# A change to a kernel

A Trainium2 kernel in raw Bass. Each change is traced through the code before it is run; then its result is given, and at the end why.

## The inputs

From the reference program:

~~~python
D_MODEL = 1024
BATCH = 1
SEQ = 512
DEPTH = 1
N_SUBLAYERS = 3
N_MOD = 3
D_FF = 2816
FFN_RES = 0.5
MLA_HEADS = 8
MLA_Q_LORA = 256
MLA_KV_LORA = 128
MLA_NOPE = 64
MLA_ROPE = 32
MLA_V = 64
MLA_THETA = 10000.0
Q_BLOCK = 128
DIL_PATTERNS = ((128, 1), (512, 4), (2048, 16))
N_DIL_GROUPS = 3
DIL_HEADS_PER_GROUP = 4
DIL_HEAD_DIM = 64
ROPE_THETA = 500000.0
ROPE_PART = DIL_HEAD_DIM // 4
DIL_QKV = 3 * N_DIL_GROUPS * DIL_HEADS_PER_GROUP * DIL_HEAD_DIM
IN_SPLITS = (MLA_Q_LORA, MLA_KV_LORA, MLA_ROPE, DIL_QKV, D_MODEL, D_MODEL)
D_IN = MLA_Q_LORA + MLA_KV_LORA + MLA_ROPE + DIL_QKV + 2 * D_MODEL
NORM_EPS = 1e-6
NEG_INF = -1e30
kernel_name = 'hybrid_mla_dilated_macaron_block'
_drawn_inputs = setup_inputs
def setup_inputs(seed: int = 0) -> dict:
    key = jax.random.key(seed)
    keys = jax.random.split(key, 25)
    f32 = jnp.float32
    def dense(k, shape, gain=1.0):
        return jax.random.normal(k, (DEPTH,) + shape, f32) * (gain * shape[0] ** -0.5)
    def gain_vec(k, dim):
        return 1.0 + 0.1 * jax.random.normal(k, (DEPTH, dim), f32)
    x = jax.random.normal(keys[0], (BATCH, SEQ, D_MODEL), f32)
    c = jax.random.normal(keys[1], (BATCH, D_MODEL), f32)
    positions = (jax.random.randint(keys[2], (BATCH, 1), 0, 2048, dtype=jnp.int32)
                 + jnp.arange(SEQ, dtype=jnp.int32)[None, :]).astype(jnp.int32)
    n_ada = N_SUBLAYERS * N_MOD * D_MODEL
    return {
        'x': x,
        'c': c,
        'positions': positions,
        'w_ada': dense(keys[3], (D_MODEL, n_ada), 0.5),
        'b_ada': 0.02 * jax.random.normal(keys[4], (DEPTH, n_ada), f32),
        'g_pre_ff1': gain_vec(keys[5], D_MODEL),
        'w_gate1': dense(keys[6], (D_MODEL, D_FF)),
        'w_up1': dense(keys[7], (D_MODEL, D_FF)),
        'w_down1': dense(keys[8], (D_FF, D_MODEL)),
        'g_post_ff1': gain_vec(keys[9], D_MODEL),
        'g_pre_mix': gain_vec(keys[10], D_MODEL),
        'w_in': dense(keys[11], (D_MODEL, D_IN)),
        'g_cq': gain_vec(keys[12], MLA_Q_LORA),
        'w_uq': dense(keys[13], (MLA_Q_LORA, MLA_HEADS * (MLA_NOPE + MLA_ROPE))),
        'g_ckv': gain_vec(keys[14], MLA_KV_LORA),
        'w_ukv': dense(keys[15], (MLA_KV_LORA, MLA_HEADS * (MLA_NOPE + MLA_V))),
        'w_o_mla': dense(keys[16], (MLA_HEADS * MLA_V, D_MODEL)),
        'w_o_dil': dense(keys[17], (DIL_HEADS_PER_GROUP * DIL_HEAD_DIM, D_MODEL)),
        'w_out': dense(keys[18], (D_MODEL, D_MODEL)),
        'g_post_mix': gain_vec(keys[19], D_MODEL),
        'g_pre_ff2': gain_vec(keys[20], D_MODEL),
        'w_gate2': dense(keys[21], (D_MODEL, D_FF)),
        'w_up2': dense(keys[22], (D_MODEL, D_FF)),
        'w_down2': dense(keys[23], (D_FF, D_MODEL)),
        'g_post_ff2': gain_vec(keys[24], D_MODEL),
    }
def setup_inputs(seed=0):
    import zlib
    import numpy as np
    out = dict(_drawn_inputs(seed))
    spreads = {}
    factors = {'g_post_ff1': 3.525, 'g_cq': 6.63, 'g_pre_ff2': 2.951, 'g_post_ff2': 3.625}
    for name, (base, spread) in spreads.items():
        noise = np.random.default_rng([zlib.crc32(name.encode()), seed]).standard_normal(out[name].shape)
        drawn = base * np.exp(spread * noise) if base else spread * noise
        out[name] = __import__('jax').numpy.asarray(drawn.astype(out[name].dtype))
    for name, factor in factors.items():
        out[name] = (out[name] * factor).astype(out[name].dtype)
    return out
~~~

## The kernel

This version passes the check below. Parts that the changes do not touch are left out, as marked.

~~~python
import math
from contextlib import ExitStack
import numpy as np
import concourse.bass as bass
from concourse import mybir
F32 = mybir.dt.float32
F32R = mybir.dt.float32r
I32 = mybir.dt.int32
ALU = mybir.AluOpType
ACT = mybir.ActivationFunctionType
AXIS = mybir.AxisListType
P = 128
# ... lines 13 to 16 left out
        self.engine, self.sem, self.n = engine, sem, 0
# ... lines 18 to 22 left out
def encoder_block(nc, ins, out):
    D = ins["x"].shape[2]
    T = ins["x"].shape[1]
    FF = ins["w_gate1"].shape[2]
    KD, KT, KF = D // P, T // P, FF // P
    QL = ins["g_cq"].shape[1]
    KVL = ins["g_ckv"].shape[1]
    NOPE, ROPE, VD = 64, 32, 64
    HM = ins["w_uq"].shape[2] // (NOPE + ROPE)
    HE = NOPE + ROPE
    MLA_SCALE = float(HE) ** -0.5
    G, HG, E = 3, 4, 64
    GW = HG * E
    DIL_SCALE = float(E) ** -0.5
    RP = E // 4
# ... lines 38 to 40 left out
    MM, MP = ROPE // 2, RP // 2
    DIL = 4
# ... lines 43 to 46 left out
    N_KV = N_LAT + KD // 2
# ... lines 48 to 50 left out
    N_V12 = N_D12 + KD
    N_MRG = N_V12 + KD // 2
    MRG = 11
    N_OUT = N_MRG + 2 * MRG
    N_GU2 = N_OUT + 2 * KD
    N_DN2 = N_GU2 + 2 * KF
# ... lines 57 to 63 stand in the diff
    DN_COUNT = (0, 2 * KF, 2 * KF + 2 * KD)
    Y_BANK = ((0, 4), (4, 0), (0, 4))
    def y_bank(d, t):
# ... lines 67 to 73 left out
    with ExitStack() as ctx:
        def sem(name):
            return ctx.enter_context(nc.semaphore(name))
        def sb(scope, name, shape, dt=F32):
            return scope.enter_context(nc.sbuf_tensor(name, shape, dt))
        dil_nm = sb(ctx, "dil_nm", [P, 2, 2, KT, 2])
        dil_z = sb(ctx, "dil_z", [P, 2, 2, KT, 2])
        x = sb(ctx, "x_resid", [P, KT, D])
        w_raw = sb(ctx, "w_raw", [P, RING, 1024])
        w_hi = sb(ctx, "w_hi", [P, RING, 1024], F32R)
        w_lo = sb(ctx, "w_lo", [P, RING, 1024], F32R)
# ... lines 85 to 92 stand in the diff
        RB_N = RB_CKV + 1
        col_a = sb(ctx, "col_a", [P, RA_N])
        col_b = sb(ctx, "col_b", [P, RB_N])
        cond = sb(ctx, "cond", [P, KD])
        ada_col = sb(ctx, "ada_col", [P, 9, KD])
        scale_col = sb(ctx, "scale_col", [P, 3, KD])
        gate_col = sb(ctx, "gate_col", [P, 3, KD])
        stat = sb(ctx, "stat", [P, 160])
        neg_half = sb(ctx, "neg_half", [P, 2])
# ... lines 102 to 113 stand in the diff
            u12 = sb(s, "u12", [P, 2, T])
            u0 = sb(s, "u0", [P, 2, T])
        with ExitStack() as s:
            q_nat = sb(s, "q_nat", [P, KT, HM * HE])
# ... lines 118 to 121 left out
            mq_hi = sb(s, "mq_hi", [P, 2, T], F32R)
            mq_lo = sb(s, "mq_lo", [P, 2, T], F32R)
# ... lines 124 to 136 left out
        with ExitStack() as s:
            qk12 = sb(s, "qk12", [P, KT, 2, 2 * GW])
            dq_hi = sb(s, "dq_hi", [P, 2, T], F32R)
            dq_lo = sb(s, "dq_lo", [P, 2, T], F32R)
            kz_hi = sb(s, "kz_hi", [P, 2, 2, T], F32R)
            kz_lo = sb(s, "kz_lo", [P, 2, 2, T], F32R)
            dpt_hi = sb(s, "dpt_hi", [P, KT, T], F32R)
# ... lines 144 to 156 stand in the diff
            upd = sb(s, "upd", [P, D])
            xn = sb(s, "xn", [P, D])
            h32 = sb(s, "h32", [P, 2, KD, P])
            a_hi = sb(s, "a_hi", [P, RING, 256], F32R)
            a_lo = sb(s, "a_lo", [P, RING, 256], F32R)
            with ExitStack() as s2:
                a_buf = sb(s2, "a_buf", [P, KF * T])
# ... lines 164 to 169 stand in the diff
                sg_b = sb(s2, "sg_b", [P, KT, T])
                mix_max = sb(s2, "mix_max", [P, T])
                mix = sb(s2, "mix", [P, 2, 4, T])
# ... lines 173 to 177 left out
        ps = ctx.enter_context(nc.psum_tensor("ps", [P, 8, 512], F32))
# ... lines 179 to 194 left out
        w_used = sem("w_used")
# ... lines 196 to 222 left out
        v12_half = sem("v12_half")
# ... lines 224 to 247 left out
        pv12_used = sem("pv12_used")
# ... lines 249 to 253 left out
        m_qk_hi = sem("m_qk_hi")
        m_qk_ready = sem("m_qk_ready")
# ... lines 256 to 267 left out
        d12_copied = sem("d12_copied")
        d12_rotated = sem("d12_rotated")
        v12_hi_ready = sem("v12_hi_ready")
        v12_ready = sem("v12_ready")
        kz_clear = sem("kz_clear")
        d_turned = sem("d_turned")
        d_qk_hi = sem("d_qk_hi")
        d_qk_ready = sem("d_qk_ready")
        d_scores = sem("d_scores")
        d_max = sem("d_max")
# ... lines 278 to 280 left out
        d_pt_ready = sem("d_pt_ready")
        pv0_used = sem("pv0_used")
        u_copied = sem("u_copied")
# ... lines 284 to 302 left out
        MU = HM * KT
        D_UNITS = [("local", p, a, t) for p in range(2) for a in range(2) for t in range(KT)] \
            + [("strided", p, 0, r) for p in range(2) for r in range(KT)]
        N_LOCAL = 4 * KT
        def chunks(t):
# ... lines 308 to 315 stand in the diff
        def w_shape(n):
            if N_LAT <= n < N_KV:
# ... lines 318 to 327 left out
        def pt_bank(v):
            kind, _, _, t = D_UNITS[v]
            if kind == "local":
                return ps[:, 5 + v % 2, 0:len(chunks(t)) * P].rearrange("p (c n) -> p c n", n=P)
            return ps[:, 5 + v % 2, :]
        def pt_free(v):
# ... lines 334 to 340 stand in the diff
        @block.sync
        def _(sp):
# ... lines 343 to 528 left out
        def _(act):
            own = Steps(act, act_own)
            copy, square = ACT.Copy, ACT.Square
# ... lines 532 to 541 left out
            def split_to(n):
                while split[0] <= min(n, N_END - 1):
                    split_block(split[0], split[0])
                    split[0] += 1
# ... lines 546 to 682 left out
            act.activation(col_a[:, :], ps[:, 0, 0:RA_N], copy).then_inc(cols_ready, 1)
# ... lines 684 to 688 left out
            act.activation(col_b[:, :], ps[:, 1, 0:RB_N], copy).then_inc(cols_ready, 1)
# ... lines 690 to 697 left out
            act.activation(sin_t[:, :, :], ang[:, 1, :, :], ACT.Sin).then_inc(trig_ready, 1)
            act.activation(cos_t[:, :, :], ang[:, 2, :, :], ACT.Sin).then_inc(trig_ready, 1)
# ... lines 700 to 702 left out
            def lat_evac(t):
                if t < 2:
                    act.wait_ge(lat_half, 1)
                else:
                    act.wait_ge(w_used, N_LAT + KD // 2)
                act.activation(lat[:, t, :], ps[:, t, 0:LAT], copy).then_inc(lat_copied, 1)
# ... lines 709 to 720 left out
            for z in range(2):
                act.activation(mk_hi[NOPE:HE, z, :].rearrange("p (t n) -> p t n", t=KT),
                               ps[NOPE:HE, 4:8, 3 * P:4 * P], copy).then_inc(krot_hi, 1)
            act.activation(c_hi[:, :, :], c_t[:, :, :], copy).then_inc(c_hi_ready, 1)
            for t in range(KT):
                if t < KT - 1:
                    act.wait_ge(mv_done, t + 1)
                else:
                    act.wait_ge(w_used, N_KV + 1)
                act.activation(mv_hi[:, t, :], ps[:, 4 + t, :], copy).then_inc(mv_hi_ready, 1)
            for t in range(KT):
                if t < KT - 1:
                    act.wait_ge(uq_done, t + 1)
                else:
                    act.wait_ge(w_used, N_UQ + 2)
# ... lines 736 to 753 stand in the diff
                    act.wait_ge(m_pt_done, v + 1)
                    if v >= 4:
# ... lines 756 to 759 left out
                if u < MU:
                    act.wait_ge(m_max, u + 1)
                    if u >= 3:
                        act.wait_ge(m_pt_done, u - 2)
# ... lines 764 to 770 stand in the diff
            split_to(N_D0 + 10)
            act.wait_ge(w_used, N_D0 + KD)
            for t in range(KT):
                act.activation(qk0[:, t, :], ps[:, 2 * t, :], copy).then_inc(d0_copied, 1)
# ... lines 775 to 783 stand in the diff
                if before:
                    act.wait_ge(d_scores, before)
                if i == 0:
                    act.wait_ge(kz_clear, 4)
                parts = [(dq_hi[:, g, :], ps[:, bank, :], DIL_SCALE)]
                parts += [(kz_hi[a * E:a * E + E, g, a, :], ps[a * E:a * E + E, bank + 1, :], 1.0) for a in range(2)]
                for dst, src, scale in parts:
                    if kind == "strided":
                        dst = dst.rearrange("p (r l) -> p r l", r=DIL)
                        src = src.rearrange("p (l r) -> p r l", r=DIL)
                    act.activation(dst, src, copy, scale=scale).then_inc(d_qk_hi, 1)
            def d_exp_unit(v):
                kind, p, a, t = D_UNITS[v]
                s = v % 3
                act.wait_ge(d_max, v + 1)
                if kind == "local":
                    w = len(chunks(t)) * P
                    act.activation(dp[:, s, 0:w], dp[:, s, 0:w], ACT.Exp, bias=dil_nm[:, 0, p, t, a:a + 1],
                                   accum_out=dil_z[:, 0, p, t, a:a + 1]).then_inc(d_exp, 1)
                else:
                    view = dp[:, s, :].rearrange("p (g a n) -> p a g n", g=2, a=2)
                    for b in range(2):
                        act.activation(view[:, b, :, :], view[:, b, :, :], ACT.Exp,
                                       bias=dil_nm[:, 1, p, t, b:b + 1],
                                       accum_out=dil_z[:, 1, p, t, b:b + 1]).then_inc(d_exp, 1)
            def d_pt_high(v):
                act.wait_ge(d_pt_done, v + 1)
                sem_, value = pt_free(v)
                if value:
                    act.wait_ge(sem_, value)
                act.activation(pt_view(dpt_hi, v), pt_bank(v), copy).then_inc(d_pt_hi, 1)
            def u_copy(i):
                if i < 4:
                    act.wait_ge(pv0_used, KT * (i + 1))
                    p, a = i // 2, i % 2
                    act.activation(u0[a * E:a * E + E, p, :], ps[a * E:a * E + E, 7, :], copy).then_inc(u_copied, 1)
                    return
                act.wait_ge(pv12_used, i - 3)
                p, r = (i - 4) // KT, (i - 4) % KT
                for a in range(2):
                    c = r % 2 * 256 + a * P
# ... lines 825 to 857 stand in the diff
                    o, i_ = mix[:, p, j, :], ps[:, 4 * p + j, :]
                    if j >= 2:
                        o = o.rearrange("p (l r) -> p r l", r=DIL)
                        i_ = i_.rearrange("p (r l) -> p r l", r=DIL)
                    act.activation(o, i_, copy).then_inc(mix_copied, 1)
            act.activation(om_hi[:, :, :], o_mla[:, :, :], copy).then_inc(om_hi_ready, 1)
# ... lines 864 to 868 left out
            for hf in range(2):
# ... lines 870 to 881 left out
                act.wait_ge(w_used, n + 4)
# ... lines 883 to 887 left out
                act.wait_ge(w_used, n + 8)
# ... lines 889 to 891 left out
                if hf == 0:
                    act.wait_ge(mixed, 2)
                    act.activation(od_hi[:, :, :], u12[:, :, :], copy).then_inc(od_hi_ready, 1)
# ... lines 895 to 904 left out
        def _(dve):
            own = Steps(dve, dve_own)
            split = [0]
            def split_block(n, s_n):
# ... lines 909 to 911 left out
                hi, lo = (ukv_hi[:, :], ukv_lo[:, :]) if s_n == N_KV else \
                    (w_hi[:, slot, 0:width], w_lo[:, slot, 0:width])
                dve.tensor_tensor(lo, w_raw[:, slot, 0:width], hi.bitcast(F32), ALU.subtract).then_inc(lo_ready, 1)
            def split_to(n):
                while split[0] <= min(n, N_END - 1):
                    split_block(split[0], split[0])
                    split[0] += 1
            def split_a(d, hf, c, s_c):
# ... lines 920 to 922 left out
                dve.tensor_tensor(a_lo[:, slot, :], src[:, bass.ds(c * T + hf * 256, 256)],
                                  a_hi[:, slot, :].bitcast(F32), ALU.subtract).then_inc(a_lo_ready, 1)
            def update(m):
                d, t = m // 4, m % 4
                dve.wait_ge(y_rms, m + 1)
                dve.wait_ge(g_ready, d + 1)
                if m:
                    dve.wait_ge(x_new, m)
                b = y_bank(d, t)
                own.mark(dve.scalar_tensor_tensor(upd[:, :], ps[:, b:b + 2, :].rearrange("p a b -> p (a b)"),
                                                  st_yr[:, m:m + 1], g_row[:, :], ALU.mult, ALU.mult))
                own.settle()
                dve.tensor_tensor(x[:, t, :], x[:, t, :], upd[:, :], ALU.add).then_inc(x_new, 1)
            def norm(m):
# ... lines 937 to 939 left out
                dve.tensor_scalar(xn[:, :], x[:, m % 4, :], st_xr[:, m:m + 1], None, ALU.mult).then_inc(xn_ready, 1)
# ... lines 941 to 951 left out
            def h_low(m):
                t = m % 4
                dve.wait_ge(h_hi_ready, m + 1)
                dve.tensor_tensor(h_lo[:, :, t * P:(t + 1) * P], h32[:, m % 2, :, :],
                                  h_hi[:, :, t * P:(t + 1) * P].bitcast(F32), ALU.subtract).then_inc(h_ready, 1)
            def add_start(v, k):
# ... lines 958 to 963 left out
                else:
                    dve.wait_ge(ada_added, j)
                    dve.scalar_tensor_tensor(acc[:, :], start_slot(j), cond[:, k:k + 1], acc[:, :],
                                             ALU.mult, ALU.add).then_inc(ada_added, 1)
# ... lines 968 to 1105 left out
            dve.scalar_tensor_tensor(scale_col[:, 0, :], ada_col[:, 1, :], 1.0, col_a[:, RA_G:RA_G + KD],
                                     ALU.add, ALU.mult).then_inc(first_scale_ready, 1)
# ... lines 1108 to 1144 left out
            dve.tensor_scalar(ang[:, 2, :, :], ang[:, 3, :, :], math.pi / 2, None, ALU.add).then_inc(sins_ready, 1)
# ... lines 1146 to 1179 left out
            dve.tensor_tensor(k_rot[:, :, NOPE + MM:HE], tmp[2], tmp[3], ALU.add).then_inc(krot_turned, 1)
# ... lines 1181 to 1187 left out
            for z in range(2):
                dve.tensor_tensor(mk_lo[NOPE:HE, z, :].rearrange("p (t n) -> p t n", t=KT),
                                  ps[NOPE:HE, 4:8, 3 * P:4 * P],
                                  mk_hi[NOPE:HE, z, :].rearrange("p (t n) -> p t n", t=KT).bitcast(F32),
                                  ALU.subtract).then_inc(krot_ready, 1)
# ... lines 1193 to 1201 left out
            qv = q_nat[:, :, :].rearrange("p t (h e) -> p t h e", e=HE)
            wide = [P, KT, HM, MM]
            dve.wait_ge(krot_turned, 1)
            rotate(qv[:, :, :, NOPE:NOPE + MM], qv[:, :, :, NOPE + MM:HE],
# ... lines 1206 to 1219 stand in the diff
                    dve.tensor_reduce(mla_nm[:, u:u + 1], ps[:, 2 + u % 3, :], AXIS.X, ALU.max, negate=True)\
                        .then_inc(m_max, 1)
                v = u - 1
                if 0 <= v < MU:
# ... lines 1224 to 1229 left out
                if 0 <= v < MU:
                    dve.wait_ge(m_pt_hi, v + 1)
                    dst = (slice(None), v // 2 % 2, slice(None), slice(v % 2 * P, v % 2 * P + P))
# ... lines 1233 to 1239 stand in the diff
                dve.tensor_tensor(v0_lo[:, t, :], ps[:, 2 * t + 1, 0:GW], v0_hi[:, t, :].bitcast(F32), ALU.subtract)\
                    .then_inc(v0_ready, 1)
            def rotate_dilated(view, t0, nt, heads, signal):
                sh = [P, nt, heads, MP]
                tmp = [rot_d[:, j, 0:nt * heads * MP].rearrange("p (t h e) -> p t h e", t=nt, h=heads)
                       for j in range(4)]
                c = cos_p[:, t0:t0 + nt, :].unsqueeze(2).broadcast_to(sh)
                s = sin_p[:, t0:t0 + nt, :].unsqueeze(2).broadcast_to(sh)
                rotate(view[:, :, :, 0:MP], view[:, :, :, MP:2 * MP], c, s, tmp, signal)
            dve.wait_ge(d0_copied, KT)
            for t in (0, 2):
                if t:
# ... lines 1252 to 1258 stand in the diff
                parts += [(kz_lo[a * E:a * E + E, g, a, :], ps[a * E:a * E + E, bank + 1, :],
                           kz_hi[a * E:a * E + E, g, a, :], False) for a in range(2)]
                dve.wait_ge(d_qk_hi, 3 * (i + 1))
                for dst, src, hi, scaled in parts:
                    if kind == "strided":
                        dst, hi = (y.rearrange("p (r l) -> p r l", r=DIL) for y in (dst, hi))
                        src = src.rearrange("p (l r) -> p r l", r=DIL)
                    if scaled:
                        dve.scalar_tensor_tensor(dst, src, DIL_SCALE, hi.bitcast(F32), ALU.mult, ALU.subtract)\
                            .then_inc(d_qk_ready, 1)
                    else:
                        dve.tensor_tensor(dst, src, hi.bitcast(F32), ALU.subtract).then_inc(d_qk_ready, 1)
            def d_max_unit(v):
# ... lines 1272 to 1276 left out
                if kind == "local":
# ... lines 1278 to 1283 left out
                    dve.tensor_reduce(dil_nm[:, 0, p, t, a:a + 1], dp[:, s, 0:w], AXIS.X, ALU.max, negate=True)\
                        .then_inc(d_max, 1)
                else:
# ... lines 1287 to 1291 left out
                    dve.tensor_reduce(dil_nm[:, 1, p, t, :],
                                      dp[:, s, :].rearrange("p (g a n) -> p a g n", g=2, a=2), AXIS.XY,
                                      ALU.max, negate=True).then_inc(d_max, 1)
            def d_pt_low(v):
                dve.wait_ge(d_pt_hi, v + 1)
                dve.tensor_tensor(pt_view(dpt_lo, v), pt_bank(v), pt_view(dpt_hi, v).bitcast(F32), ALU.subtract)\
# ... lines 1298 to 1335 stand in the diff
                for j, stat_ in enumerate((dil_nm, dil_z)):
                    flat = buf[:, 2 * j:2 * j + 2, :]
                    for s in range(2):
                        dve.tensor_copy(flat[:, s, :].rearrange("p (t a e) -> p t a e", t=KT, a=2, e=E),
                                        stat_[:, s, p, :, :].unsqueeze(3).broadcast_to([P, KT, 2, E]))\
                            .then_inc(mix_wide, 1)
            def mix_scales(p):
# ... lines 1343 to 1347 left out
                dve.tensor_tensor(mix[:, p, 0, :], mix_max[:, :], mix[:, p, 0, :], ALU.subtract).then_inc(mix_diff, 1)
                dve.tensor_tensor(mix[:, p, 2, :], mix_max[:, :], mix[:, p, 2, :], ALU.subtract).then_inc(mix_diff, 1)
            def mix_outputs(p):
                dve.wait_ge(mix_exp, 2 * (p + 1))
                dve.wait_ge(u_copied, 4 + 4 * KT)
# ... lines 1353 to 1363 left out
                dve.tensor_tensor(u12[:, p, :], u12[:, p, :], z12, ALU.mult).then_inc(mixed, 1)
            for hf in range(2):
# ... lines 1366 to 1384 left out
                dve.wait_ge(w_used, n + 10)
                dve.wait_ge(ga_ready, KT * (hf + 1))
                for t in range(KT):
                    dve.tensor_tensor(sg_a[:, t, :], sg_a[:, t, :], ps[:, om + t, :], ALU.mult).then_inc(om_added, 1)
# ... lines 1389 to 1394 left out
                dve.wait_ge(w_used, n + 11)
# ... lines 1396 to 1406 left out
        def _(pe):
            def product(dst, a, b, start, stop, **kw):
                (a_h, a_l), (b_h, b_l) = a, b
                pe.matmul(dst, a_h, b_h, start=start, stop=False, **kw)
                pe.matmul(dst, a_h, b_l, start=False, stop=False, **kw)
                return pe.matmul(dst, a_l, b_h, start=False, stop=stop, **kw)
# ... lines 1413 to 1415 left out
            def w(n, a, b):
                return w_hi[:, n % RING, a:b], w_lo[:, n % RING, a:b]
            def h(k, tokens):
                return h_hi[:, k, tokens], h_lo[:, k, tokens]
            def arrived(n):
                pe.wait_ge(lo_ready, n + 1)
# ... lines 1422 to 1478 left out
            def down(d):
# ... lines 1480 to 1491 left out
                def last_chunks(c0):
                    for t in range(2):
                        for c in (c0, c0 + 1):
# ... lines 1495 to 1501 left out
                            if t:
                                i.then_inc(w_used, 1)
# ... lines 1504 to 1540 left out
            turn(ps[:, 0, 0:RA_N], rows_a[0:RA_N, :]).then_inc(rows_turned, 1)
# ... lines 1542 to 1544 left out
            turn(ps[:, 1, 0:RB_N], rows_b[0:RB_N, :]).then_inc(rows_turned, 1)
# ... lines 1546 to 1554 left out
            for half in range(2):
# ... lines 1556 to 1559 left out
                for b in range(KD // 2):
# ... lines 1561 to 1568 left out
                    if half:
                        i.then_inc(w_used, 1)
                if half == 0:
                    i.then_inc(lat_half, 1)
            for t in range(KT):
# ... lines 1574 to 1578 left out
                turn(ps[0:HE, 4 + t, 3 * P:4 * P], k_rot[:, t, :]).then_inc(lat_turned, 1)
# ... lines 1580 to 1583 left out
            for t in range(KT):
# ... lines 1585 to 1587 left out
                i.then_inc(mv_done if t < KT - 1 else w_used, 1)
            arrived(N_UQ + 1)
            for t in range(KT):
                if t == 2:
                    pe.wait_ge(mv_ready, KT)
                for k in range(2):
# ... lines 1594 to 1596 left out
                    if t == KT - 1:
                        i.then_inc(w_used, 1)
                if t < KT - 1:
                    i.then_inc(uq_done, 1)
            def m_operands(hd):
                if hd == 0:
                    pe.wait_ge(q_rotated, 1)
                else:
                    pe.wait_ge(m_qk_ready, 2 * hd)
                for t in range(KT):
                    turn(ps[0:HE, 0, t * P:(t + 1) * P], q_nat[:, t, hd * HE:(hd + 1) * HE])
                product(ps[:, 1, :], tuple(y[:, hd * P:(hd + 1) * P] for y in (ukv_hi, ukv_lo)),
                        tuple(y[:, 2, :] for y in (c_hi, c_lo)), True, True).then_inc(m_turned, 1)
            def m_values(j):
# ... lines 1611 to 1614 left out
                for c in range(KT):
                    i = product(ps[:, 7, half * 256:half * 256 + 256],
                                tuple(y[:, c, hd // 2 * P:(hd // 2 + 1) * P] for y in (mv_hi, mv_lo)),
# ... lines 1618 to 1624 stand in the diff
                    hd, t = u // KT, u % KT
                    pe.wait_ge(m_qk_ready, 2 * hd + 2)
                    if u >= 3:
                        pe.wait_ge(m_exp, u - 2)
                    product(ps[:, 2 + u % 3, :], tuple(y[0:HE, hd % 2, t * P:(t + 1) * P] for y in (mq_hi, mq_lo)),
                            tuple(y[0:HE, hd % 2, :] for y in (mk_hi, mk_lo)), True, True).then_inc(m_scores, 1)
                v = u - 3
                if 0 <= v < MU:
                    pe.wait_ge(m_normed, v + 1)
                    if v >= 2:
                        pe.wait_ge(m_pt_ready, v - 1)
# ... lines 1636 to 1642 stand in the diff
                n = N_D0 + k
                arrived(n)
                if k == 0:
                    pe.wait_ge(m_out_copied, HM)
# ... lines 1647 to 1650 left out
                i.then_inc(w_used, 1)
            for k in range(KD):
# ... lines 1653 to 1661 left out
                i.then_inc(w_used, 1)
            def d_operands(i):
                kind, g, p, bank, _ = PREP[i]
                if kind == "local":
# ... lines 1666 to 1673 stand in the diff
                            src = qk0[:, t, m * GW + p * P:m * GW + (p + 1) * P]
                        else:
                            src = qk12[:, t, m, g * GW + p * P:g * GW + (p + 1) * P]
                        j = turn(ps[:, bank + m, t * P:(t + 1) * P], src)
                j.then_inc(d_turned, 1)
            def d_scores_unit(v):
# ... lines 1680 to 1685 stand in the diff
                    c = chunks(t)
                    cols = slice(c[0] * P, (c[-1] + 1) * P)
# ... lines 1688 to 1695 stand in the diff
                i.then_inc(d_scores, 1)
            def d_turn_unit(v):
                kind, _, _, t = D_UNITS[v]
                n = len(chunks(t)) if kind == "local" else 4
# ... lines 1700 to 1705 stand in the diff
            def d_values(v):
                kind, p, a, t = D_UNITS[v]
                pe.wait_ge(d_pt_ready, v + 1)
                if kind == "local":
                    for kc in pv0_steps(t):
                        q = chunks(kc)
                        cols = slice(q[0] * P, (q[-1] + 1) * P)
                        if kc == 0 and v >= KT:
                            pe.wait_ge(u_copied, v // KT)
                        product(ps[:, 7, cols], tuple(y[:, kc, p * P:(p + 1) * P] for y in (v0_hi, v0_lo)),
                                tuple(y[:, kc, cols] for y in (dpt_hi, dpt_lo)), kc == 0, kc == KT - 1,
# ... lines 1717 to 1764 stand in the diff
                for j, src in enumerate((0, 2, 1, 3)):
                    for t in range(KT):
# ... lines 1767 to 1775 left out
            for hf in range(2):
                n = N_MRG + hf * MRG
                ga, gb, om, od = M_BANKS[hf]
                for m, bank in ((0, ga), (1, gb)):
# ... lines 1780 to 1785 left out
                    for b in range(KD // 2):
# ... lines 1787 to 1794 left out
                        i.then_inc(w_used, 1)
                pe.wait_ge(ga_ready, KT * (hf + 1))
                pe.wait_ge(om_ready, 1)
                for b in range(2):
# ... lines 1799 to 1804 left out
                    i.then_inc(w_used, 1)
# ... lines 1806 to 1812 left out
                i.then_inc(w_used, 1)
# ... lines 1814 to 1830 left out
~~~

## The check

Each version is built for the chip and then run in the instruction-level simulator with its race detector on. The run must end, and the outputs must be finite and agree with the reference within bounds. A version can fail by a data race, a semaphore race, a deadlock, NaN or inf, wrong values, a read of memory that it has not written, or a refusal by the build. The simulator fills memory that was never written with NaN and refuses most reads of bytes that still belong to an earlier tile.

## Change 1, to the kernel above

~~~diff
--- before.py
+++ after.py
@@ -57,7 +57,7 @@
     N_END = N_DN2 + 2 * KF
     RING = 4
     LEAD = 2
-    TOP_WORDS = 22264
+    TOP_WORDS = 23032
     GU_BASE = (N_GU1, N_GU2)
     DN_BASE = (N_DN1, N_OUT, N_DN2)
     DN_CHUNKS = (KF, KD, KF)
@@ -85,8 +85,6 @@
         h_hi = sb(ctx, "h_hi", [P, KD, T], F32R)
         h_lo = sb(ctx, "h_lo", [P, KD, T], F32R)
         ident = sb(ctx, "ident", [P, P])
-        rows_a = sb(ctx, "rows_a", [P, P])
-        rows_b = sb(ctx, "rows_b", [P, P])
         RA_B, RA_C, RA_G = 0, 9 * KD, 10 * KD
         RA_N = 13 * KD
         RB_GP, RB_CQ, RB_CKV = 0, 3 * KD, 3 * KD + QL // P
@@ -102,12 +100,10 @@
         pos_i = sb(ctx, "pos_i", [P, KT], I32)
         pos_f = sb(ctx, "pos_f", [P, KT])
         inv_freq = sb(ctx, "inv_freq", [P, MM + MP])
-        ang = sb(ctx, "ang", [P, 4, KT, MM + MP])
         cos_t = sb(ctx, "cos_t", [P, KT, MM + MP])
         sin_t = sb(ctx, "sin_t", [P, KT, MM + MP])
         mask0 = sb(ctx, "mask0", [P, 3, P])
         mask12 = sb(ctx, "mask12", [P, 2, P])
-        residue = sb(ctx, "residue", [P, P])
         with ExitStack() as s:
             sb(s, "below_the_top", [P, TOP_WORDS])
             o_mla = sb(s, "o_mla", [P, HM // 2, T])
@@ -144,13 +140,15 @@
             dpt_lo = sb(s, "dpt_lo", [P, KT, T], F32R)
             dp = sb(s, "dil_p", [P, 3, T])
             rot_d = sb(s, "rot_d", [P, 4, 4 * HG * MP])
+            v0_hi = sb(s, "v0_hi", [P, KT, GW], F32R)
+            v0_lo = sb(s, "v0_lo", [P, KT, GW], F32R)
+            v12b_hi = sb(s, "v12b_hi", [P, 2, 2 * GW], F32R)
+            v12b_lo = sb(s, "v12b_lo", [P, 2, 2 * GW], F32R)
             with ExitStack() as s2:
                 qk0 = sb(s2, "qk0", [P, KT, 2 * GW])
-                v0_hi = sb(s2, "v0_hi", [P, KT, GW], F32R)
-                v0_lo = sb(s2, "v0_lo", [P, KT, GW], F32R)
             with ExitStack() as s2:
-                v12_hi = sb(s2, "v12_hi", [P, KT, 2 * GW], F32R)
-                v12_lo = sb(s2, "v12_lo", [P, KT, 2 * GW], F32R)
+                v12a_hi = sb(s2, "v12a_hi", [P, 2, 2 * GW], F32R)
+                v12a_lo = sb(s2, "v12a_lo", [P, 2, 2 * GW], F32R)
         g_row = sb(ctx, "g_row", [P, D])
         with ExitStack() as s:
             junk = sb(s, "junk", [P, D])
@@ -164,6 +162,10 @@
                 silu = sb(s2, "silu", [P, 2, T])
                 ada_raw = sb(s2, "ada_raw", [P, 4, D])
                 ada_acc = sb(s2, "ada_acc", [P, D])
+                rows_a = sb(s2, "rows_a", [P, P])
+                rows_b = sb(s2, "rows_b", [P, P])
+                ang = sb(s2, "ang", [P, 4, KT, MM + MP])
+                residue = sb(s2, "residue", [P, P])
             with ExitStack() as s2:
                 m_t = sb(s2, "m_t", [P, KD * T])
                 sg_a = sb(s2, "sg_a", [P, KT, T])
@@ -308,8 +310,16 @@
             return range(max(0, t - 1), min(KT, t + 2))
         def pv0_steps(t):
             return [] if t == 0 else [t - 1] if t < KT - 1 else [t - 1, t]
-        PREP = [("local", 0, 0, 0, 0), ("local", 1, 1, 0, 0), ("strided", 0, 0, 4, 8), ("strided", 1, 0, 6, 16),
-                ("strided", 0, 1, 0, 20), ("strided", 1, 1, 0, 20)]
+        PREP = [("local", 0, 0, 0, 0), ("local", 1, 1, 5, 0), ("strided", 0, 0, 0, 8), ("strided", 1, 0, 3, 16),
+                ("strided", 0, 1, 0, 20), ("strided", 1, 1, 2, 20)]
+        PREP_AT = {1: (1,), 11: (2,), 16: (3,), 20: (4, 5)}
+        ROTATE_AT = (3, 5, 7, 9)
+        V12_PRODUCTS = {v: range(2 * v - 2, 2 * v) for v in range(1, 9)}
+        V12_PRODUCTS.update({v: range(16 + 3 * (v - 13), min(32, 19 + 3 * (v - 13))) for v in range(13, 19)})
+        V12_COPIES = {10: (0, 1), 19: (2, 3)}
+        def v12(r):
+            hi, lo = ((v12a_hi, v12a_lo), (v12b_hi, v12b_lo))[r // 2]
+            return hi[:, r % 2, :], lo[:, r % 2, :]
         STAGED = KF * T // D
         M_BANKS = ((0, 4, 0, 4), (4, 0, 4, 0))
         G_BANK = (2, 0, 2)
@@ -334,7 +344,7 @@
             if v < N_LOCAL:
                 h, t = v // KT, v % KT
                 return pv0_used, max(0, KT * (h - 1) + min(t + 2, KT)) if h else 0
-            return (pv0_used, N_LOCAL) if v < N_LOCAL + KT else (pv12_used, v - N_LOCAL - KT + 1)
+            return (pv0_used, v - KT + 1) if v < N_LOCAL + KT else (pv12_used, v - N_LOCAL - KT + 1)
         def start_slot(j):
             return a_buf[:, j * D:(j + 1) * D] if j < STAGED else ada_raw[:, j % 4, :]
         block = ctx.enter_context(nc.Block())
@@ -736,18 +746,21 @@
                 act.activation(q_nat[:, t, :].rearrange("p (a b) -> p a b", a=2), ps[:, 2 * t:2 * t + 2, 0:384],
                                copy).then_inc(q_copied, 1)
             split_to(N_D0 + 3)
-            def m_operands(h):
+            def m_query(h):
                 z = h % 2
                 act.wait_ge(m_turned, h + 1)
                 if h >= 2:
                     act.wait_ge(m_scores, KT * (h - 1))
                 act.activation(mq_hi[0:HE, z, :], ps[0:HE, 0, :], copy, scale=MLA_SCALE).then_inc(m_qk_hi, 1)
+            def m_key(h):
+                z = h % 2
                 act.activation(mk_hi[0:NOPE, z, :], ps[0:NOPE, 1, :], copy).then_inc(m_qk_hi, 1)
             def m_out_copy(h):
                 act.wait_ge(m_pv, 2 * h + 2)
                 a = h % 2 * VD
                 act.activation(o_mla[a:a + VD, h // 2, :], ps[a:a + VD, 7, :], copy).then_inc(m_out_copied, 1)
-            m_operands(0)
+            m_query(0)
+            m_key(0)
             for u in range(MU + 4):
                 v = u - 3
                 if 0 <= v < MU:
@@ -764,7 +777,9 @@
                     act.activation(mp[:, u % 3, :], ps[:, 2 + u % 3, :], ACT.Exp, bias=mla_nm[:, u:u + 1],
                                    accum_out=mla_z[:, u:u + 1]).then_inc(m_exp, 1)
                 if u % KT == 1 and u // KT + 1 < HM:
-                    m_operands(u // KT + 1)
+                    m_query(u // KT + 1)
+                if u % KT == 2 and u // KT + 1 < HM:
+                    m_key(u // KT + 1)
                 if u >= 8 and u % KT == 0:
                     m_out_copy(u // KT - 2)
             m_out_copy(HM - 1)
@@ -775,9 +790,10 @@
                 act.activation(v0_hi[:, t, :], ps[:, 2 * t + 1, 0:GW], copy).then_inc(v0_hi_ready, 1)
             split_to(N_V12 + 2)
             act.wait_ge(w_used, N_D12 + KD)
-            for t in range(KT):
+            def d12_copy(t):
                 act.activation(qk12[:, t, :, :], ps[:, 2 * t:2 * t + 2, :], copy).then_inc(d12_copied, 1)
-            split_to(N_V12 + 3)
+            d12_copy(0)
+            d12_copy(1)
             def d_operands(i):
                 kind, g, _, bank, before = PREP[i]
                 act.wait_ge(d_turned, i + 1)
@@ -825,33 +841,28 @@
                     o = u12[a * E:a * E + E, p, :].rearrange("p (l r) -> p r l", r=DIL)[:, r, :]
                     act.activation(o, ps[a * E:a * E + E, 7, c:c + P], copy).then_inc(u_copied, 1)
             d_operands(0)
-            for v in range(N_LOCAL + 4):
-                if v == 2:
-                    d_operands(1)
-                if 0 <= v - 3 < N_LOCAL:
-                    d_pt_high(v - 3)
-                if v < N_LOCAL:
-                    d_exp_unit(v)
-                if v >= 8 and v % KT == 0:
-                    u_copy(v // KT - 2)
-            u_copy(3)
-            d_operands(2)
-            d_operands(3)
-            split_to(N_MRG + 2)
-            act.wait_ge(w_used, N_V12 + 4)
-            for t in range(KT):
-                act.activation(v12_hi[:, t, :], ps[:, t, :], copy).then_inc(v12_hi_ready, 1)
-            split_to(N_MRG + 3)
-            for v in range(N_LOCAL, len(D_UNITS) + 4):
-                if v == 20:
-                    d_operands(4)
-                    d_operands(5)
-                if N_LOCAL <= v - 3 < len(D_UNITS):
+            d12_copy(2)
+            d12_copy(3)
+            split_to(N_V12 + 3)
+            for v in range(len(D_UNITS) + 5):
+                for i in PREP_AT.get(v, ()):
+                    d_operands(i)
+                if 0 <= v - 3 < len(D_UNITS):
                     d_pt_high(v - 3)
                 if v < len(D_UNITS):
                     d_exp_unit(v)
-                if N_LOCAL <= v - 4 < len(D_UNITS):
-                    u_copy(v - 4 - N_LOCAL + 4)
+                for r in V12_COPIES.get(v, ()):
+                    if r < 2:
+                        act.wait_ge(v12_half, 1)
+                    else:
+                        act.wait_ge(w_used, N_V12 + 4)
+                    act.activation(v12(r)[0], ps[:, r % 2, :], copy).then_inc(v12_hi_ready, 1)
+                if v in (8, 12, 16, 20):
+                    u_copy(v // KT - 2)
+                if v - 5 >= N_LOCAL:
+                    u_copy(v - 5 - N_LOCAL + 4)
+                if 20 < v < 25:
+                    split_to(N_MRG + v - 21)
             for p in range(2):
                 act.wait_ge(mix_spread, p + 1)
                 for j in range(4):
@@ -1206,14 +1217,18 @@
                    cos_m.unsqueeze(2).broadcast_to(wide), sin_m.unsqueeze(2).broadcast_to(wide),
                    [rot_m[:, j, :].rearrange("p (t h e) -> p t h e", t=KT, h=HM) for j in range(4)], q_rotated)
             split_to(N_D0 + 3)
-            def m_operands(h):
+            def m_query(h):
+                z = h % 2
+                dve.wait_ge(m_qk_hi, 2 * h + 1)
+                dve.scalar_tensor_tensor(mq_lo[0:HE, z, :], ps[0:HE, 0, :], MLA_SCALE, mq_hi[0:HE, z, :].bitcast(F32),
+                                         ALU.mult, ALU.subtract).then_inc(m_qk_ready, 1)
+            def m_key(h):
                 z = h % 2
                 dve.wait_ge(m_qk_hi, 2 * h + 2)
-                dve.scalar_tensor_tensor(mq_lo[0:HE, z, :], ps[0:HE, 0, :], MLA_SCALE, mq_hi[0:HE, z, :].bitcast(F32),
-                                         ALU.mult, ALU.subtract).then_inc(m_qk_ready, 1)
                 dve.tensor_tensor(mk_lo[0:NOPE, z, :], ps[0:NOPE, 1, :], mk_hi[0:NOPE, z, :].bitcast(F32),
                                   ALU.subtract).then_inc(m_qk_ready, 1)
-            m_operands(0)
+            m_query(0)
+            m_key(0)
             for u in range(MU + 4):
                 if u < MU:
                     dve.wait_ge(m_scores, u + 1)
@@ -1233,7 +1248,9 @@
                     dve.tensor_tensor(mpt_lo[dst], ps[:, 5 + v % 2, :].rearrange("p (c n) -> p c n", c=KT),
                                       mpt_hi[dst].bitcast(F32), ALU.subtract).then_inc(m_pt_ready, 1)
                 if u % KT == 1 and u // KT + 1 < HM:
-                    m_operands(u // KT + 1)
+                    m_query(u // KT + 1)
+                if u % KT == 2 and u // KT + 1 < HM:
+                    m_key(u // KT + 1)
             split_to(N_D0 + 10)
             for t in range(KT):
                 dve.wait_ge(v0_hi_ready, t + 1)
@@ -1252,7 +1269,6 @@
                     dve.wait_ge(d0_rotated, 1)
                 rotate_dilated(qk0[:, t:t + 2, :].rearrange("p t (h e) -> p t h e", e=E), t, 2, 2 * HG, d0_rotated)
             split_to(N_V12 + 2)
-            split_to(N_V12 + 3)
             def d_operands(i):
                 kind, g, _, bank, _ = PREP[i]
                 parts = [(dq_lo[:, g, :], ps[:, bank, :], dq_hi[:, g, :], True)]
@@ -1298,38 +1314,29 @@
                     .then_inc(d_pt_ready, 1)
             dve.wait_ge(kz_clear, 4)
             d_operands(0)
-            v12n = qk12[:, :, :, :].rearrange("p t m (h e) -> p t (m h) e", e=E)
-            for v in range(N_LOCAL + 4):
-                if v == 2:
-                    d_operands(1)
-                if v < N_LOCAL:
+            qk12_heads = qk12[:, :, :, :].rearrange("p t m (h e) -> p t (m h) e", e=E)
+            split_to(N_V12 + 3)
+            for v in range(len(D_UNITS) + 5):
+                for i in PREP_AT.get(v, ()):
+                    d_operands(i)
+                if v < len(D_UNITS):
                     d_max_unit(v)
-                if 0 <= v - 3 < N_LOCAL:
+                if 0 <= v - 3 < len(D_UNITS):
                     d_pt_low(v - 3)
-                if v in (4, 8, 10, 12):
-                    t = (4, 8, 10, 12).index(v)
+                if v in ROTATE_AT:
+                    t = ROTATE_AT.index(v)
                     if t == 0:
                         dve.wait_ge(d12_copied, KT)
                         dve.wait_ge(d0_rotated, 2)
                     else:
                         dve.wait_ge(d12_rotated, t)
-                    rotate_dilated(v12n[:, t:t + 1, :, :], t, 1, 4 * HG, d12_rotated)
-            d_operands(2)
-            d_operands(3)
-            split_to(N_MRG + 2)
-            for t in range(KT):
-                dve.wait_ge(v12_hi_ready, t + 1)
-                dve.tensor_tensor(v12_lo[:, t, :], ps[:, t, :], v12_hi[:, t, :].bitcast(F32), ALU.subtract)\
-                    .then_inc(v12_ready, 1)
-            split_to(N_MRG + 3)
-            for v in range(N_LOCAL, len(D_UNITS) + 4):
-                if v == 20:
-                    d_operands(4)
-                    d_operands(5)
-                if v < len(D_UNITS):
-                    d_max_unit(v)
-                if N_LOCAL <= v - 3 < len(D_UNITS):
-                    d_pt_low(v - 3)
+                    rotate_dilated(qk12_heads[:, t:t + 1, :, :], t, 1, 4 * HG, d12_rotated)
+                for r in V12_COPIES.get(v, ()):
+                    dve.wait_ge(v12_hi_ready, r + 1)
+                    hi, lo = v12(r)
+                    dve.tensor_tensor(lo, ps[:, r % 2, :], hi.bitcast(F32), ALU.subtract).then_inc(v12_ready, 1)
+                if 20 < v < 25:
+                    split_to(N_MRG + v - 21)
             dve.wait_ge(d_exp, N_LOCAL + 2 * (len(D_UNITS) - N_LOCAL))
             dve.wait_ge(pv12_used, 2 * KT)
             for p, buf in enumerate((sg_a, sg_b)):
@@ -1618,7 +1625,7 @@
                                 tuple(y[:, j % 2, c, :] for y in (mpt_hi, mpt_lo)), c == 0, c == KT - 1)
                 i.then_inc(m_pv, 1)
             m_operands(0)
-            for u in range(MU + 4):
+            for u in range(MU + 5):
                 if u % KT == 1 and u // KT + 1 < HM:
                     m_operands(u // KT + 1)
                 if u < MU:
@@ -1636,7 +1643,7 @@
                     for c in range(KT):
                         i = turn(ps[:, 5 + v % 2, c * P:(c + 1) * P], mp[:, v % 3, c * P:(c + 1) * P])
                     i.then_inc(m_pt_done, 1)
-                v = u - 4
+                v = u - 5
                 if v >= 0 and v % 2:
                     m_values(v // 2)
             for k in range(KD):
@@ -1666,8 +1673,8 @@
                     pe.wait_ge(d0_rotated, 2)
                 else:
                     pe.wait_ge(d12_rotated, KT)
-                if i in (1, 4, 5):
-                    pe.wait_ge(d_qk_ready, 3 * i)
+                pe.wait_ge(*((d12_copied, 1), (d12_copied, KT), (v12_ready, 2), (d_max, 15), (v12_ready, 4),
+                             (d_max, 20))[i])
                 for m in range(2):
                     for t in range(KT):
                         if kind == "local":
@@ -1680,6 +1687,8 @@
                 kind, p, a, t = D_UNITS[v]
                 if v >= 3:
                     pe.wait_ge(d_max, v - 2)
+                else:
+                    pe.wait_ge(d12_copied, 3)
                 bank = 2 + v % 3
                 if kind == "local":
                     pe.wait_ge(d_qk_ready, 3 * (p + 1))
@@ -1688,8 +1697,8 @@
                     product(ps[:, bank, 0:len(c) * P], tuple(y[:, p, t * P:(t + 1) * P] for y in (dq_hi, dq_lo)),
                             tuple(y[:, p, a, cols] for y in (kz_hi, kz_lo)), True, True).then_inc(d_scores, 1)
                     return
+                pe.wait_ge(d_qk_ready, 3 * (2 * p + 4))
                 for g in range(2):
-                    pe.wait_ge(d_qk_ready, 3 * (2 * p + g + 3))
                     i = product(ps[:, bank, g * 256:(g + 1) * 256].rearrange("p (a n) -> p a n", a=2),
                                 tuple(y[:, g, t * P:(t + 1) * P] for y in (dq_hi, dq_lo)),
                                 tuple(y[:, g, :, t * P:(t + 1) * P] for y in (kz_hi, kz_lo)), True, True)
@@ -1700,6 +1709,8 @@
                 pe.wait_ge(d_exp, v + 1 if v < N_LOCAL else N_LOCAL + 2 * (v - N_LOCAL + 1))
                 if v >= 2:
                     pe.wait_ge(d_pt_ready, v - 1)
+                else:
+                    pe.wait_ge(d_qk_ready, 6)
                 for c in range(n):
                     i = turn(ps[:, 5 + v % 2, c * P:(c + 1) * P], dp[:, v % 3, c * P:(c + 1) * P])
                 i.then_inc(d_pt_done, 1)
@@ -1717,48 +1728,41 @@
                                 skip_group_check=True).then_inc(pv0_used, 1)
                     return
                 wv = v - N_LOCAL
+                pe.wait_ge(v12_ready, t + 1)
                 pe.wait_ge(u_copied, 4 + 2 * wv)
                 for g in range(2):
                     i = product(ps[:, 7, t % 2 * 256:(t % 2 + 1) * 256],
-                                tuple(y[:, t, g * GW + p * P:g * GW + (p + 1) * P] for y in (v12_hi, v12_lo)),
+                                tuple(y[:, g * GW + p * P:g * GW + (p + 1) * P] for y in v12(t)),
                                 tuple(y[:, wv % KT, g * 256:(g + 1) * 256] for y in (dpt_hi, dpt_lo)),
                                 g == 0, g == 1)
                 i.then_inc(pv12_used, 1)
-            pe.wait_ge(d12_copied, KT)
+            def v12_product(m):
+                k, r = m % 16 // 2, m // 16 * 2 + m % 2
+                n = N_V12 + k // 2
+                if m < 16:
+                    arrived(n)
+                if m == 0:
+                    pe.wait_ge(d_qk_ready, 3)
+                if m == 16:
+                    pe.wait_ge(d_qk_ready, 9)
+                i = product(ps[:, r % 2, :], h(k, slice(r, T, DIL)), w(n, k % 2 * 512, (k % 2 + 1) * 512),
+                            k == 0, k == KD - 1)
+                if m == 15:
+                    i.then_inc(v12_half, 1)
+                if m >= 16 and m % 4 == 3:
+                    i.then_inc(w_used, 1)
             d_operands(0)
-            for v in range(N_LOCAL + 4):
-                if v == 2:
-                    d_operands(1)
-                if v < N_LOCAL:
-                    d_scores_unit(v)
-                if 0 <= v - 3 < N_LOCAL:
-                    d_turn_unit(v - 3)
-                if v - 4 >= 0:
-                    d_values(v - 4)
-            pe.wait_ge(u_copied, 4)
-            pe.wait_ge(d_pt_ready, N_LOCAL)
-            d_operands(2)
-            d_operands(3)
-            for b in range(KD // 2):
-                n = N_V12 + b
-                arrived(n)
-                for kk in range(2):
-                    k = 2 * b + kk
-                    for r in range(KT):
-                        i = product(ps[:, r, :], h(k, slice(r, T, DIL)), w(n, kk * 512, (kk + 1) * 512),
-                                    k == 0, k == KD - 1)
-                i.then_inc(w_used, 1)
-            pe.wait_ge(v12_ready, KT)
-            for v in range(N_LOCAL, len(D_UNITS) + 4):
-                if v == 20:
-                    d_operands(4)
-                    d_operands(5)
+            for v in range(len(D_UNITS) + 5):
+                for i in PREP_AT.get(v, ()):
+                    d_operands(i)
+                for m in V12_PRODUCTS.get(v, ()):
+                    v12_product(m)
                 if v < len(D_UNITS):
                     d_scores_unit(v)
-                if N_LOCAL <= v - 3 < len(D_UNITS):
+                if 0 <= v - 3 < len(D_UNITS):
                     d_turn_unit(v - 3)
-                if v - 4 >= N_LOCAL:
-                    d_values(v - 4)
+                if v - 5 >= 0:
+                    d_values(v - 5)
             pe.wait_ge(u_copied, 4 + 4 * KT)
             for p, buf in enumerate((sg_a, sg_b)):
                 pe.wait_ge(mix_wide, 4 * (p + 1))
~~~

### Trace

1. The diff, hunk by hunk.
- TOP_WORDS goes 22264 to 23032.
- `rows_a`, `rows_b`, `ang`, `residue` leave the outer scope for the scope that holds `a_buf`.
- `v0_*` and the new `v12b_*` become permanent in the dilated scope. `v12a_*` overlays `qk0`.
- PREP gets banks 0, 5, 0, 3, 0, 2. PREP_AT, ROTATE_AT, V12_PRODUCTS and V12_COPIES place the work by unit.
- `pt_free` is loosened for units 16 to 18.
- MLA: `m_operands` splits into `m_query` and `m_key` on ACT and DVE. PE values run one step later.
- `d12_copy` is split around `d_operands(0)`.
- The two dilated loops merge into one of 29 steps on ACT, DVE and PE. Values lag by 5. The N_MRG splits move to v = 21..24.

2. Space. The removed outer words are 128+128+128 and `ang` 4·4·24 = 384, in all 768. TOP_WORDS grows by 768, so `o_mla`, `u12`, `u0` keep their addresses.

The dilated scope in words: `qk12` 4096, dq 2048, kz 4096, dpt 4096, `dp` 1536, `rot_d` 512, v0 2048, v12b 2048, overlay 2048, in all 22528. That is under 23032, so it stays below `o_mla`.

The start scope ends at 8192+11264+1024+4096+1024+768 = 26368 from a base 768 lower, the same absolute end as before. The top scope ends at 27128 from that base, also unmoved. No growth.

3. Who else holds the moved start buffers? They sit at 25600..26368, over `u12` (25080..26104) and `u0` (from 26104). The first overwrite is `u_copy(0)` at ACT v=8. `rows_*` are turned before `cols_ready`; `ang` is read by ACT's own `Sin` long before. The readers of `residue` are in left-out lines; its name fits mask building, and ACT waits `kz_clear` and `d_max` before v=8. Nothing printed contradicts this order.

4. `v12a` over `qk0`: is `qk0` still read? Its last readers are preps 0 and 1 (`kind == "local"`), the latter at PE v=1. ACT writes `v12(r)[0]` for r=0,1 at v=10 after `act.wait_ge(v12_half, 1)`, raised by product m=15 at PE v=8. The skill's TensorE page has matmuls completing in program order, so prep 1 is over. DVE's low half waits `v12_hi_ready`. Who writes v12b: r=2,3 at v=19, before values of unit 18 need `v12_ready` 3.

5. MLA split. DVE `m_query` waits `m_qk_hi` 2h+1, exactly ACT's query copy; `m_key` waits 2h+2. While ACT reads bank 1, DVE reads bank 0, so no bank meets. ACT's key copy relies on `m_turned` and `m_scores` from its earlier `m_query`. PE's next `m_operands` waits `m_qk_ready` 2·hd, both halves. Scores of head 1 at u=4 need 4, filled at u=2.

Values now: pair 0 at u=6, pair 1 at u=8, pair 15 at u=36, inside range(37). ACT `m_out_copy(0)` at u=8 wants `m_pv` 2, given by PE u=8; PE's work there needs only earlier ACT steps. The wait under `if v >= 4` is left out; a need of pair 0 for v=4 (ACT u=7) and pair 1 for v=6 (u=9) would be met in time.

6. Start of the dilated phase. The D12 results occupy banks 2t, 2t+1. Prep 0 (banks 0, 1) waits `d12_copied` 1. Scores 0..2 (banks 2, 3, 4) wait 3, which frees banks 2..5. Prep 1 (5, 6) waits 4, which also frees bank 7 for values. ACT's `d_operands(0)` stands between copies 1 and 2: can it block? It wants prep 0, which wants `d0_rotated` 2 and one copy only. No cycle.

Turns 0 and 1 enter banks 5, 6 after `d_qk_ready` 6, when both engines have left prep 1.

7. Banks 0, 1 through the loop.
- m=0 waits `d_qk_ready` 3. DVE waited for all three ACT copies, so both readers are gone.
- m=0..15 at v=1..8: k = 0..7, r alternates 0, 1, each bank one group.
- Copies at v=10; prep 2 at v=11 waits `v12_ready` 2.
- m=16 at v=13 waits `d_qk_ready` 9, after prep 2. m=16..31 end at v=18.
- Copies at v=19 wait `w_used` N_V12+4; increments at m=19, 23, 27, 31 count blocks 0..3.
- Prep 4 at v=20 waits `v12_ready` 4.
Each handover has a wait on DVE, the later reader.

8. Banks 2, 3, 4. Prep 3 (3, 4) at v=16 waits `d_max` 15: units 13 (bank 3) and 14 (bank 4) are read; unit 15 is in bank 2. Unit 16 (bank 3) then waits `d_qk_ready` 12. Prep 5 (2, 3) waits `d_max` 20: units 18 and 19 are read. Unit 20 (bank 4) waits 18, and unit 21 (bank 2) follows it.

Operands: prep 2 overwrites g=0 after `d_scores` 8, prep 3 g=1 after 16, preps 4 and 5 after 20. `d12_rotated` 4 arrives from DVE v=9, before v=11.

9. `pt_free` for units 16..19: 13, 14, 15, 16. Values read chunk `wv % KT`. Local head 3 reads chunk 0 at pv0 count 13 (unit 13), chunk 1 at 14, and 2 and 3 at 15 and 16. If `pt_view`, left out, writes the chunk that values read, the counts fit exactly. Unit 20 waits `pv12_used` 1.

For locals: unit 4 waits 2, reached by values(2) at PE v=7; ACT asks at v=7, after the turn PE already issued.

10. Deadlock at the crowded steps.
- v=16: PE prep 3 needs DVE v=14. ACT and DVE begin v=16 with `d_operands(3)`. ACT `u_copy(2)` wants `pv0_used` 12, values(11) at PE v=16.
- v=19: ACT `d_pt_high(16)` needs values(13), PE v=18.
- v=20: ACT first takes preps 4 and 5, then `u_copy(3)` wants 16, values(15) at PE v=20.
- v=21: values(16) wants `u_copied` 4; `u_copy(4)` follows in ACT's same step.
- v=28: `u_copy(11)` brings `u_copied` to 20, which PE awaits.
Local values(5) at v=10 want `u_copied` 1, made at ACT v=8. No cycle appears.

11. Weights. DVE and ACT split N_V12+3 before the loop; `arrived(N_V12+3)` comes at v=7. N_MRG+0..3 reuse the slots after `w_used` N_V12+4, already waited for at v=19. DVE's half follows the high part.

12. End. `sg_a` and `sg_b` cover dpt_lo, `dp` and `rot_d`; DVE keeps `pv12_used` 8 and all of `d_exp`. `mix` (16896..20992) now covers parts of v0, v12b and v12a, and ACT writes it after `mix_spread`, behind PE's last values.

13. Weighing. No fault found. The riskiest new access is prep 5 and the V12 products sharing banks with scores and operands, closed by `(v12_ready, 2), (d_max, 15), (v12_ready, 4), (d_max, 20)` together with the `d_qk_ready` waits of steps 7 and 8. What remains is hidden: the readers of `residue`, `pt_view`, and the sync engine's loads. The forecast is a pass.

Verdict before the run: it passes the check (chance of passing: 83 in 100).

### Result

The version passed the check.

## Why change 1 passed

A near version failed with a data race:

~~~text
PsumBankConflict: PSUM bank conflict (core 0): Activation READ(ps) and the earlier PE WRITE(ps) both use PSUM bank 3, partitions 0-31, and nothing orders them: the earlier instruction is PE instruction #3084 and engine Activation is only synchronized with PE instructions through #3072.
Prior Instruction I-7040 :  PE Matmult out=[dt.float32@ps_set+1536:[[4096, 128], [1, 256]]] in=[dt.float32r@kz_hi_set:[[2048, 128], [512, 2], [1, 128]], dt.float32r@dq_lo_set:[[1024, 128], [1, 128]]] start_tensor_calc=False stop_tensor_calc=True tile_size=(128, 128) tile_position=(0, 0) 
[cut]
~~~

From that version to this one:

~~~diff
--- before.py
+++ after.py
@@ -345,5 +345,5 @@
                 h, t = v // KT, v % KT
                 return pv0_used, max(0, KT * (h - 1) + min(t + 2, KT)) if h else 0
-            return (pv0_used, N_LOCAL) if v < N_LOCAL + KT else (pv12_used, v - N_LOCAL - KT + 1)
+            return (pv0_used, v - KT + 1) if v < N_LOCAL + KT else (pv12_used, v - N_LOCAL - KT + 1)
         def start_slot(j):
             return a_buf[:, j * D:(j + 1) * D] if j < STAGED else ada_raw[:, j % 4, :]
@@ -1698,6 +1698,6 @@
                             tuple(y[:, p, a, cols] for y in (kz_hi, kz_lo)), True, True).then_inc(d_scores, 1)
                     return
+                pe.wait_ge(d_qk_ready, 3 * (2 * p + 4))
                 for g in range(2):
-                    pe.wait_ge(d_qk_ready, 3 * (2 * p + g + 3))
                     i = product(ps[:, bank, g * 256:(g + 1) * 256].rearrange("p (a n) -> p a n", a=2),
                                 tuple(y[:, g, t * P:(t + 1) * P] for y in (dq_hi, dq_lo)),
~~~

The easiest place to break is strided unit 16, whose score bank is `2 + v % 3` = 3 while prep 3 holds banks 3 and 4. PE turns prep 3 into those banks at v=16; ACT and DVE then read them. `pe.wait_ge(d_qk_ready, 3 * (2 * p + 4))` is 12 for unit 16, and the twelfth increment is DVE's last read for prep 3; DVE in turn waits for ACT's copies.

The near version waited inside the loop: 9 before `g` = 0, a count that preps 0 to 2 reach without prep 3. Its message fits: PE's write to `ps_set+1536` (bank 3), 256 columns, with `dq_lo`, is the third matmul of that half. Nine V12 matmuls (m=25..27) plus three give twelve after prep 3's turns, as 3072 to 3084 says. ACT's read is likely prep 3's copy. The skill's PSUM page states the rule: engines sharing a bank and quadrant need a semaphore, so on a chip the near version could collide there or let ACT or DVE read overwritten operands (not run).

The other differing line prevents a deadlock (not run): with `N_LOCAL`, ACT's `d_pt_high(16)` at v=19 needs `values(15)` at PE v=20, behind prep 4's `(v12_ready, 4)`, which needs ACT's copies later in v=19.

The trace in hindsight. The forecast was right. Step 8 decided it: unit 16 in bank 3 waits for `d_qk_ready` 12, which is the very line the near version lacked. Steps 9 and 10 also hold: unit 16's wait of 13 is met by `values(13)` at PE v=18, so ACT passes v=19. Step 3 rested on unseen readers of `residue`, step 9 on `pt_view`, step 5 on the wait under `if v >= 4`, and step 8 on `d_max` marking the score bank as read; the simulator pass settles these for the checker only.

To carry over. When operand preparation is moved into a pipelined loop and shares PSUM banks with later results, check that the first result written to each shared bank waits for the last read of the whole preparation, not merely for the operands of its own half.
